# A change to a kernel

A Trainium2 kernel in Tile. Each change is traced through the code before it is run; then its result is given, and at the end why.

## The inputs

From the reference program:

~~~python
D_MODEL = 1024
BATCH = 1
SEQ = 512
DEPTH = 2
CHUNK = 64
N_EVEN = (DEPTH + 1) // 2
N_ODD = DEPTH // 2
EPS = 1e-6
POOL_WINDOWS = (2, 4, 8, 16)
POOL_GROUP = D_MODEL // 8
POOL_WIDTH = POOL_GROUP * len(POOL_WINDOWS)
SC_WIDTH = D_MODEL // 2
SC_GROUPS = 8
CONV_WIDTH = 3
AB_IN = POOL_WIDTH + 3 * SC_WIDTH
AB_OUT = POOL_WIDTH + SC_WIDTH
GLA_HEADS = 4
GLA_DK = D_MODEL // 2
GLA_DV = D_MODEL
GLA_HK = GLA_DK // GLA_HEADS
GLA_HV = GLA_DV // GLA_HEADS
GLA_RANK = 16
GLA_TAU = 16.0
GLA_IN = 2 * GLA_DK + 2 * GLA_DV + GLA_RANK
D_FF = 2816
kernel_name = "hybrid_pool_shortconv_gla_convffn"
_drawn_inputs = setup_inputs
def setup_inputs(seed: int = 0) -> dict:
    key = jax.random.key(seed)
    ks = jax.random.split(key, 24)
    nrm = jax.random.normal
    f = jnp.float32
    return {
        "x": nrm(ks[0], (BATCH, SEQ, D_MODEL), f),
        "mix_norm": 1.0 + 0.02 * nrm(ks[1], (DEPTH, D_MODEL), f),
        "ffn_norm": 1.0 + 0.02 * nrm(ks[2], (DEPTH, D_MODEL), f),
        "ab_w_in": nrm(ks[3], (N_EVEN, D_MODEL, AB_IN), f) * D_MODEL ** -0.5,
        "pool_w": nrm(ks[4], (N_EVEN, len(POOL_WINDOWS), POOL_GROUP, POOL_GROUP), f) * POOL_GROUP ** -0.5,
        "pool_b": 0.02 * nrm(ks[5], (N_EVEN, POOL_WIDTH), f),
        "pool_scale": 1.0 + 0.02 * nrm(ks[6], (N_EVEN, POOL_WIDTH), f),
        "sc_conv_w": nrm(ks[7], (N_EVEN, CONV_WIDTH, SC_WIDTH), f) * CONV_WIDTH ** -0.5,
        "sc_conv_b": 0.02 * nrm(ks[8], (N_EVEN, SC_WIDTH), f),
        "ab_w_out": nrm(ks[9], (N_EVEN, AB_OUT, D_MODEL), f) * AB_OUT ** -0.5,
        "gla_w_in": nrm(ks[10], (N_ODD, D_MODEL, GLA_IN), f) * D_MODEL ** -0.5,
        "gla_w_g2": nrm(ks[11], (N_ODD, GLA_RANK, GLA_DK), f) * GLA_RANK ** -0.5,
        "gla_b_g": 0.1 * nrm(ks[12], (N_ODD, GLA_DK), f),
        "gla_norm": 1.0 + 0.02 * nrm(ks[13], (N_ODD, GLA_HV), f),
        "gla_w_out": nrm(ks[14], (N_ODD, GLA_DV, D_MODEL), f) * GLA_DV ** -0.5,
        "ffn_w_up": nrm(ks[15], (DEPTH, D_MODEL, 2 * D_FF), f) * D_MODEL ** -0.5,
        "ffn_conv_w": nrm(ks[16], (DEPTH, CONV_WIDTH, D_FF), f) * CONV_WIDTH ** -0.5,
        "ffn_conv_b": 0.02 * nrm(ks[17], (DEPTH, D_FF), f),
        "ffn_w_down": nrm(ks[18], (DEPTH, D_FF, D_MODEL), f) * D_FF ** -0.5,
        "final_norm": 1.0 + 0.02 * nrm(ks[19], (D_MODEL,), f),
    }
def setup_inputs(seed=0):
    import zlib
    import numpy as np
    out = dict(_drawn_inputs(seed))
    spreads = {}
    factors = {'ffn_norm': 2.883,
     'pool_b': 3.753,
     'pool_scale': 4.369,
     'sc_conv_b': 4.108,
     'gla_b_g': 3.266,
     'gla_norm': 6.956,
     'ffn_conv_b': 4.32,
     'final_norm': 2.848}
    for name, (base, spread) in spreads.items():
        noise = np.random.default_rng([zlib.crc32(name.encode()), seed]).standard_normal(out[name].shape)
        drawn = base * np.exp(spread * noise) if base else spread * noise
        out[name] = __import__('jax').numpy.asarray(drawn.astype(out[name].dtype))
    for name, factor in factors.items():
        out[name] = (out[name] * factor).astype(out[name].dtype)
    return out
~~~

## The kernel

This version passes the check below. Parts that the changes do not touch are left out, as marked.

~~~python
from contextlib import ExitStack
import concourse.bass as bass
import concourse.tile as tile
from concourse import mybir
from concourse._compat import with_exitstack
F32 = mybir.dt.float32
F32R = mybir.dt.float32r
I32 = mybir.dt.int32
RSQRT_BITS = float(0x5F3759DF)
AF = mybir.ActivationFunctionType
ALU = mybir.AluOpType
P = 128
T = 512
D = 1024
KD = D // P
# ... lines 16 to 18 left out
CHUNK = 64
NCH = T // CHUNK
NTT = T // P
HEADS = 4
EPS = 1e-6
# ... lines 24 to 28 left out
WBLK = 1024
WPITCH = WBLK + 64
SKEW = 19
# ... lines 32 to 35 left out
H = T // 2
HK = KD // 2
QUARTER = HK * P
TILE_ORDER = (0, 4, 1, 5, 2, 6, 3, 7)
UNIT = 1.364
MM = 0.2272
PAIR = 7 * UNIT
PLAIN = 8 * UNIT
NORM = 0.46
PE_AT = {"p1": 0, "p2": 1, "p6": 3, "p5": 5, "p7": 6, "p4": 9, "p3": 11}
LEFT = {
    "p1": ("a1", 0), "p2": ("a1", 1), "p6": ("s2", 0), "p5": ("s31p", 1), "p7": ("s31p", 0), "p4": ("a2", 1),
    "p3": ("a2", 0),
}
DOWN_SEVEN = ("p1", "p2", "p6", "p5", "p7", "p3", "p4")
PE_AT_FIRST = {"p1": 0, "p2": 1, "p3": 2, "p6": 3, "p5": 4, "p7": 7, "p4": 9}
PE_AT_LAST = {"p1": 0, "p2": 1, "p6": 3, "p5": 5, "p7": 6, "p3": 7, "p4": 8}
HD = HK + 2
NPLAIN = NF - 2 * HD
DOWN_K = (5, 5)
DOWN_AT = (0, 5)
EXTRA = 2 * P
DOWN_UNIT = UNIT * HD / HK
EXTRA_AT = {"a1": (0, 0), "s31p": (0, 2), "s2": (1, 0), "a2": (1, 1)}
DOWN_LEFT = [NPLAIN + i for i in range(HK)] + [NF - 4, NF - 3]
DOWN_RIGHT = [NPLAIN + HK + i for i in range(HK)] + [NF - 2, NF - 1]
NDOWN = 4
VLOW = (1.6, 1.6, 1.6, 1.6)
ROWS = (1.6, 0.6, 3.6)
SILU = 5.6
ROOT = 2.2
L31 = (-1.4, -1.4)
# ... lines 68 to 73 stand in the diff
_n = 0
for _name, _w in (
    ("mix0", 8), ("mix1", 8), ("ffn0", 8), ("ffn1", 8), ("fin", 8),
    ("pool_b", 4), ("pool_scale", 4), ("sc_w", 12), ("sc_b", 4),
    ("b_g", 4), ("gnorm", 2),
    ("fw0", 66), ("fw1", 66), ("fb0", 22), ("fb1", 22),
):
    COLS[_name] = _n
    _n += _w
NCOLS = _n
@with_exitstack
def trunk_kernel(ctx, tc, xT, cols, w_first, w_lead, w_ab, w_pool, w_abo, w_vg, w_qk, w_r, w_g2, w_go, w_up, w_dn, w_ds, w_de, out):
    nc = tc.nc
    V, S, G, PE = nc.vector, nc.scalar, nc.gpsimd, nc.tensor
    cp = ctx.enter_context(tc.tile_pool(name="cp", bufs=1))
    big = ctx.enter_context(tc.tile_pool(name="big", bufs=NBIG))
    wp = ctx.enter_context(tc.tile_pool(name="wp", bufs=3))
    wsp = ctx.enter_context(tc.tile_pool(name="wsp", bufs=4))
    hp = ctx.enter_context(tc.tile_pool(name="hp", bufs=2))
    sp = ctx.enter_context(tc.tile_pool(name="sp", bufs=2))
    ps = ctx.enter_context(tc.tile_pool(name="ps", bufs=8, space=bass.MemoryType.PSUM))
    def slot(dt=F32, name="s"):
        return big.tile([P, T], dt, tag="s", name=name)
    stage = {}
    def open_stage(name, bufs=NSIDE):
        if "stack" in stage:
            stage["stack"].close()
        stage["stack"] = ctx.enter_context(ExitStack())
        stage[name] = stage["stack"].enter_context(tc.tile_pool(name=name, bufs=bufs))
    def side(dt=F32, name="s"):
        return stage["side"].tile([P, T], dt, tag="s", name=name)
    open_stage("side")
    def half(name):
        return hp.tile([P, H], F32, tag="h", name=name)
    def bank(name="ps"):
        return ps.tile([P, T], F32, tag="ps", name=name)
    xall = cp.tile([P, KD * T], F32, tag="x", name="xall")
    x3 = xall.rearrange("p (k t) -> p k t", k=KD)
# ... lines 112 to 115 left out
    def col(name, i=0):
        c = COLS[name] + i
        return colt[:, c : c + 1]
    gains = cp.tile([P, KD], F32, tag="gains", name="gains")
    lead = []
    def lead_load(k0, k1):
        raw = wp.tile([P, WBLK], F32, tag="raw", name="raw_lead")[:, : (k1 - k0) * T]
        src = w_lead[k0 - 1 : k1 - 1].rearrange("k p n -> p k n")
# ... lines 124 to 127 left out
    first = wp.tile([P, WBLK], F32, tag="raw", name="raw_lead")[:, : T + KD]
# ... lines 129 to 146 left out
    ones = cp.tile([P, P], F32, tag="ones", name="ones")
# ... lines 148 to 150 left out
    warm_in = sp.tile([P, 1], F32, tag="warm", name="warm_in", bufs=1)
    S.activation(warm_in, ones[:, 0:1], AF.Abs_reciprocal_sqrt)
    warm = ps.tile([P, T], F32, tag="ps", name="warm")
# ... lines 154 to 157 left out
    eps_t = cp.tile([P, 1], F32, tag="eps", name="eps_t")
# ... lines 159 to 161 left out
    ident = cp.tile([P, P], F32, tag="ident", name="ident")
# ... lines 163 to 167 left out
    def f32(ap):
        return ap.bitcast(F32)
# ... lines 170 to 173 left out
        yield from ((j, k0, kt) for k0, kt in zip(DOWN_AT, DOWN_K) for j in range(4))
        yield from ((j, k0, kt) for j in range(4, KD) for k0, kt in zip(DOWN_AT, DOWN_K))
# ... lines 176 to 193 left out
    order = weight_order()
    ready = []
    loads = []
    fetched = [0]
    def fetch_steps():
# ... lines 199 to 202 left out
        raw = wp.tile([P, WBLK], F32, tag="raw", name="raw")[:, :m]
        loads.append(nc.sync.dma_start(raw, src).ins)
        parts = []
        def high():
            parts.append(wsp.tile([P, WPITCH], F32R, tag="hi", name="hi")[:, h0 : h0 + m])
            S.activation(parts[0], raw, AF.Copy)
        def low():
            parts.append(wsp.tile([P, WPITCH], F32R, tag="lo", name="lo")[:, h0 : h0 + m])
            V.tensor_tensor(parts[1], raw, f32(parts[0]), ALU.subtract)
            ready.append([t.rearrange("p (k n) -> p k n", k=kt) for t in parts])
        return high, low
    def fetch():
        high, low = fetch_steps()
        high()
        low()
    def ensure(n):
        while fetched[0] < n:
            fetch()
    def weights():
        while len(ready) <= AHEAD and fetched[0] < NBLOCKS:
            fetch()
        return ready.pop(0)
    pending = []
    done = [0]
    def after(n, fn):
        pending.append((done[0] + n, fn))
    def tick():
        done[0] += 1
        due = [p for p in pending if p[0] <= done[0]]
        for p in due:
            pending.remove(p)
        for p in due:
            p[1]()
    def accumulate(out, wh, wl, ah, al, first=True, last=True, step=None, cut=0, loose=False, each=None):
        n = len(ah)
        if cut:
            accumulate(out, wh, wl, ah[:cut], al[:cut], first, False)
            accumulate(out, wh[:, cut:, :], wl[:, cut:, :], ah[cut:], al[cut:], False, last)
            return
        for i, (w, a) in enumerate(((wh, ah), (wh, al), (wl, ah))):
            for k in range(n):
                PE.matmul(
                    out, w[:, k, :], a[k], start=first and i == 0 and k == 0, stop=last and i == 2 and k == n - 1,
                    skip_group_check=loose,
                )
                if each:
                    each()
            if step:
                step()
    def project(rhs_h, rhs_l, fl, advance=True, cut=0):
        h, l = weights()
        o = bank(fl)
        accumulate(o, h, l, rhs_h, rhs_l, cut=cut)
        if advance:
            tick()
        return o
    def pre_split(k, gname):
        done = S.activation(xh[k], x[k], AF.Copy, scale=col(gname, k))
        V.scalar_tensor_tensor(xl[k], x[k], col(gname, k), f32(xh[k]), ALU.mult, ALU.subtract)
        return done.ins
    def square_acc(k, acc, ts=slice(0, T), queued=False):
        if k == 0 and ts.start == 0:
            S.activation(acc[:, ts], x[0][:, ts], AF.Square)
            return
        sq = slot(name="sq")
        S.activation(sq[:, ts], x[k][:, ts], AF.Square)
        if queued:
            G.dma_start(acc, sq, accum_op=ALU.add)
        else:
            V.tensor_tensor(acc[:, ts], acc[:, ts], sq[:, ts], ALU.add)
    def rsqrt_small(dst, ssum, n, width, between=None):
        v = sp.tile([P, n], F32, tag=f"v{n}", name="v")
        V.tensor_scalar(v, ssum, 1.0 / width, EPS, ALU.mult, ALU.add)
        y = sp.tile([P, n], F32, tag=f"y{n}", name="y")
        S.activation(y, ssum, AF.Abs_reciprocal_sqrt, bias=eps_t, scale=1.0 / width)
# ... lines 278 to 283 left out
    def norm_wide(acc, width, name="rs"):
        ah, al = slot(F32R, "nh"), slot(F32R, "nl")
        y, t, rs = slot(name="ny"), slot(name="nt"), slot(name=name)
        b = []
        def totals():
            b.append(bank("ss"))
            PE.matmul(b[0], ones_r, ah, start=True, stop=False)
            PE.matmul(b[0], ones_r, al, start=False, stop=True)
# ... lines 292 to 301 left out
    def spread_small(y, n):
        b = bank("bc")[:, : n * P]
        for c in range(n):
            PE.matmul(
                b[:, c * P : (c + 1) * P], y[:, c : c + 1].broadcast_to([P, P]), ident, start=True, stop=True
            )
        return b
    def sums(acc, c0=0, n=NTT):
# ... lines 310 to 313 left out
    def norm_rows(acc, first, second):
        y4 = sp.tile([P, NTT], F32, tag="y4", name="y4")
        rs = slot(name="rs")
# ... lines 317 to 320 left out
        acc = []
# ... lines 322 to 333 left out
    def scaled(o, rs, tag):
# ... lines 335 to 337 left out
    lo_t, hi_t = slice(0, H), slice(H, T)
    k1, k2 = range(HK), range(HK, KD)
    def mix_parts(i, gname, minus_gain):
        m = {}
        def scale():
# ... lines 343 to 350 left out
        def sums():
# ... lines 352 to 358 left out
        def high():
            m["h"] = {}
            for n in (1, 0):
                m["h"][n] = slot(F32R, "th")
                S.activation(m["h"][n], m["t"][n], AF.Copy)
        def low():
            parts = {}
            for n in (1, 0):
                lo = slot(F32R, "tl")
                V.tensor_tensor(lo, m["t"][n], f32(m["h"][n]), ALU.subtract)
                parts[n] = m["h"][n], lo
            return parts
        return scale, first_sum, sums, high, low
    def operands(mixed):
        def of_x(ks, ts):
            return [xh[k][:, ts] for k in ks], [xl[k][:, ts] for k in ks]
        def of_mix(n, ts):
            return [mixed[i][n][0][:, ts] for i in k1], [mixed[i][n][1][:, ts] for i in k1]
        return {
            "p1": lambda: of_x(k1, lo_t), "p2": lambda: of_x(k2, lo_t), "p3": lambda: of_x(k2, hi_t),
            "p5": lambda: of_mix(0, lo_t), "p7": lambda: of_mix(0, hi_t),
            "p6": lambda: of_mix(1, lo_t), "p4": lambda: of_mix(1, hi_t),
        }
    events = []
    def at(t, fn):
        events.append((t, len(events), fn))
    planned = (mybir.EngineType.PE, mybir.EngineType.DVE, mybir.EngineType.Activation)
    tail = {}
    def run_plan():
        steps = sorted(events, key=lambda e: e[:2])
        events.clear()
        with tc.manual_schedule(engines=set(planned)):
            for n, (_, _, fn) in enumerate(steps):
# ... lines 392 to 398 stand in the diff
                tail[ins.engine] = ins
    def block(t_load, t_high, t_low):
        steps = []
        at(t_load, lambda: steps.extend(fetch_steps()))
        at(t_high, lambda: steps[0]())
        at(t_low, lambda: steps[1]())
    def seven_weights(src, base, pool, sums, behind=False, lead=None, later=0.0, begin=(26.0, 20.0, 15.4, 9.7), early=0.0, low31=None):
        w = {}
        def load_sum():
            s31 = w["s31"] = stage[pool].tile([P, WBLK], F32, tag="sum", name="s31", bufs=sums)
            part = src[:, None, D : D + QUARTER].broadcast_to([P, 2, QUARTER])
            nc.sync.dma_start(s31.rearrange("p (a n) -> p a n", a=2), part)
        def add_sum():
            part = src.rearrange("p (a n) -> p a n", a=4)[:, 0:4:3, :]
            G.dma_start(w["s31"].rearrange("p (a n) -> p a n", a=2), part, accum_op=ALU.add)
        def load_left():
            w["raw", 0] = wp.tile([P, WBLK], F32, tag="raw", name="raw")
            nc.sync.dma_start(w["raw", 0], src[:, :D])
        def load_right():
            w["raw", 1] = wp.tile([P, WBLK], F32, tag="raw", name="raw")
            nc.sync.dma_start(w["raw", 1][:, QUARTER:], src[:, D + QUARTER :])
        def tiles(kind, wide):
            if wide:
                return wsp.tile([P, WPITCH], F32R, tag=kind, name=kind)[:, SKEW : SKEW + WBLK]
            tag, bufs = "s" + kind[0], 2 if pool == "up" else 1
            return stage[pool].tile([P, T + 64], F32R, tag=tag, name=tag, bufs=bufs)[:, SKEW : SKEW + T]
        def high(name, src, wide=True):
            h = tiles("hi", wide)
            S.activation(h, src(), AF.Copy)
            w[name] = (h, src)
        def low(name, wide=True):
            h, src = w[name]
            lo = tiles("lo", wide)
            V.tensor_tensor(lo, src(), f32(h), ALU.subtract)
            w[name] = (h, lo)
# ... lines 434 to 440 left out
            V.tensor_tensor(s2, w["raw", 0][:, QUARTER:], s2, ALU.subtract)
# ... lines 442 to 464 left out
        for n, (t, step) in enumerate(zip(when, steps)):
            at(base + t + ((0, 0, 1.2, 1.2, 0.6, 0.6)[lead or 0] if 3 <= n <= 6 else later if n == 0 else 0.0) - (early if n < 7 else 0.0), step)
        return w
    def extra_weights(src, base, queued):
        e = {}
        blocks = src.rearrange("p (a n) -> p a n", a=4)
        def load():
            raw = e["raw"] = wp.tile([P, WBLK], F32, tag="raw", name="raw_e")
            if queued:
                nc.sync.dma_start(raw[:, : 2 * EXTRA], src[:, : 2 * EXTRA])
                e["s31"] = raw[:, 2 * EXTRA :].rearrange("p (a n) -> p a n", a=2)
                nc.sync.dma_start(e["s31"], blocks[:, 2:3, :].broadcast_to([P, 2, EXTRA]))
            else:
                nc.sync.dma_start(raw[:, : 3 * EXTRA], src[:, : 3 * EXTRA])
# ... lines 479 to 489 left out
        def sums():
# ... lines 491 to 493 left out
        def part(kind, i, lo, hi):
            if (kind, i) not in e:
                e[kind, i] = wsp.tile([P, WPITCH], F32R, tag=kind, name=f"{kind}_e")[:, SKEW : SKEW + WBLK]
            return e[kind, i][:, lo:hi], e["xe" if i else "raw"][:, lo:hi]
        def high(*args):
            h, raw = part("hi", *args)
            S.activation(h, raw, AF.Copy)
        def low(*args):
            h = part("hi", *args)[0]
            low, raw = part("lo", *args)
            V.tensor_tensor(low, raw, f32(h), ALU.subtract)
        whole, sums_31, left, right = (0, 0, 2 * EXTRA), (0, 2 * EXTRA, WBLK), (1, 0, EXTRA), (1, EXTRA, 3 * EXTRA)
        for t, step in zip(ET if queued else (-10.6, *ET[1:]), (
            load, queued_sum, load_right, lambda: high(*whole), lambda: low(*whole), first_sums, sums,
            lambda: high(*left), lambda: low(*left), lambda: high(*sums_31), lambda: low(*sums_31),
            lambda: high(*right), lambda: low(*right),
        )):
            at(base + t, step)
        return e
    def seven_product(w, b, ops, name, out, first, ts, only=None, low_last=False, extra=None):
        if out not in b:
            b[out] = bank("st" + out)
        piece, side = LEFT[name]
        ks = [slice(side * QUARTER + k * P, side * QUARTER + (k + 1) * P) for k in range(HK)]
        h, lo = [[t[:, c] for c in ks] for t in w[piece]]
        if extra:
            i, c = EXTRA_AT[piece]
            ks = [slice((c + side) * EXTRA + k * P, (c + side) * EXTRA + (k + 1) * P) for k in range(HD - HK)]
            h, lo = [x0 + [extra[e, i][:, c] for c in ks] for x0, e in ((h, "hi"), (lo, "lo"))]
        ah, al = ops[name]()
        for i in range(3) if only is None else (only,):
            wt, a = ((h, ah), (lo, ah), (h, al))[i] if low_last else ((h, ah), (h, al), (lo, ah))[i]
            for k in range(len(a)):
                PE.matmul(
                    b[out][:, ts], wt[k], a[k],
                    start=first and i == 0 and k == 0, stop=i == 2 and k == len(a) - 1,
                    skip_group_check=True,
                )
# ... lines 532 to 541 left out
        def part(n, ks, first, last):
            if first:
                o[n] = (bank(name), *ready.pop(0))
            out, h, lo = o[n]
            accumulate(out, h[:, ks, :], lo[:, ks, :], y_h[ks], y_l[ks], first, last, loose=True)
        for ks, first in ((slice(0, 6), True), (slice(6, KD), False)):
# ... lines 548 to 558 left out
        parts = [mix_parts(i, gname, minus) for i in range(HK)]
        sq = {}
        def outputs(n, j, e):
            def low():
                V.scalar_tensor_tensor(xl[j], x[j], col(gname, j), f32(xh[j]), ALU.mult, ALU.subtract)
            def square():
                sq[n] = acc if n == 0 else slot(name="sq")
                S.activation(sq[n], x[j], AF.Square)
                if 0 < n < KD - 1 and n != 2:
                    G.dma_start(acc if n % 2 else sq[2], sq[n], accum_op=ALU.add)
# ... lines 569 to 592 left out
    def ffn(l, acc, mixed, finish, ahead, halves_last=False):
        rs, norm = norm_wide(acc, D)
# ... lines 595 to 608 left out
        def seven(j, base):
            b, q = {}, {}
            w = seven_weights(w_up[l, j], base, "up", 3, j <= 3, j if j < 6 else None, 0.8 if j in (6, 7) else 0.0)
            def product(*args):
                if not rhs:
                    rhs.update(operands(mixed))
                seven_product(w, b, rhs, *args)
            def keep(dst):
                S.activation(dst, b["x"][:, :H], AF.Copy)
# ... lines 618 to 631 left out
            ):
                apart = j in (0, NF - 1)
                if apart and name == "p3":
                    out, first = "w", True
                when = PE_AT_FIRST if j == 0 else PE_AT_LAST if j == NF - 1 else PE_AT
                t = base + when[name] * UNIT + (NORM if j == 0 and when[name] > 4 else 0.0)
                for i in range(3) if j == 0 and name in ("p2", "p3") else (None,):
                    wait = 1.5 * UNIT if (name, i) == ("p2", 2) else (i or 0) * UNIT / 3
                    at(t + wait, lambda a=(name, out, first, ts, i, j == 0 and name in ("p2", "p3")): product(*a))
            late = UNIT + NORM if j == 0 else 0.0
# ... lines 642 to 645 left out
            after = base + PAIR + (NORM + 1.6 if j == 0 else NORM + 0.5 if j == 1 else 0.0)
# ... lines 647 to 655 left out
        def split_m():
            j = len(mh)
            pool = stage["dn"] if j < NDOWN // 2 else big
            mh.append(pool.tile([P, T], F32R, tag="s", name="mh"))
            ml.append(pool.tile([P, T], F32R, tag="s", name="ml"))
            split(mh[j], ml[j], ms[j])
        mixed_m = {}
        def mix_m(i, t):
# ... lines 664 to 674 left out
            def sums():
# ... lines 676 to 685 left out
            def tb_part():
                h, lo = (xh[HK + i], xl[HK + i]) if i < HK else (slot(F32R, "eh"), slot(F32R, "el"))
                split(h, lo, ms[DOWN_RIGHT[i]])
                mixed_m["p6", i] = h[:, hi_t], lo[:, hi_t]
                mixed_m["p4", i] = h[:, lo_t], lo[:, lo_t]
            at(t, low_part)
            at(t + 0.4, right_part)
            at(t + 1.1, sums)
            at(t + 3.4, ta_part)
            at(t + 4.0, tb_part)
        for t, part in zip((5.9, 6.3, 7.99 * UNIT, 11.5, 12.0, 12.7, 13.4, 14.1), norm):
            at(t, part)
        def gelu_table():
            ready_in = sp.tile([P, 1], F32, tag="warm", name="warm", bufs=1)
# ... lines 700 to 702 left out
        base = 5 * UNIT
# ... lines 704 to 706 left out
        base -= PAIR
        at(base + 5.6, lambda: open_stage("dn", NDOWN))
        for t in (5.8, 6.6, 8.0, 10.3, 10.9, 14.5, 15.2, 16.4, 17.6, 18.3):
            at(base + t, split_m)
        for i in range(HD):
            mix_m(i, base + MIXT[i])
        o, late, ops = {}, {}, {}
        def down(j, k0, kt):
            h, lo = ready.pop(0)
            first = j not in o
            if j not in o:
                o[j] = bank("dn")
            accumulate(o[j], h, lo, mh[k0 : k0 + kt], ml[k0 : k0 + kt], first, k0 + kt == NPLAIN, loose=True)
        def down_half(half, k0, kt):
            if half == 0:
                late[k0] = ready.pop(0)
            h, lo = late[k0]
            ts = slice(half * H, half * H + H)
            if k0 == 0:
                o["half"] = bank("dn")
            accumulate(
                o["half"][:, :H], h, lo,
# ... lines 729 to 739 stand in the diff
                b["yz"] = o.get(2 * p)
                out, first, ts = {
                    "p1": ("x", True, lo_t), "p2": ("yz", False, lo_t), "p6": ("x", False, lo_t),
# ... lines 743 to 755 stand in the diff
            at(base + 3 * DOWN_UNIT + 0.1, lambda: keep("kk", hi_t))
            at(base + 4 * DOWN_UNIT + 0.2, lambda: add_p5("kk"))
            at(base + 5 * DOWN_UNIT + 0.1, lambda: keep("uu", hi_t))
            at(base + 5 * DOWN_UNIT + 0.6, lambda: add_p5("uu"))
            at(base + 7 * DOWN_UNIT + 0.1, lambda: keep("uu", lo_t))
            return q
        def add_x(j, out, ts=slice(0, T), queued=False):
            V.tensor_tensor(out, out, rs[:, ts], ALU.mult)
            if queued:
                G.dma_start(x[j], out, accum_op=ALU.add)
            else:
                V.tensor_tensor(x[j][:, ts], out, x[j][:, ts], ALU.add)
        def free_left(p):
            kk = parts[p]["kk"]
            V.tensor_tensor(kk, o[2 * p], kk, ALU.add)
        def add_right(p, queued=False):
# ... lines 772 to 782 stand in the diff
        def plain_down(j, n=None):
            nonlocal t
            while blocks and n != 0 and (blocks[0][0] == j or (j == 0 and blocks[0][0] < 4)):
                jj, k0, kt = blocks.pop(0)
# ... lines 787 to 798 stand in the diff
            t += 7 * DOWN_UNIT
        def done_left(p, then):
            at(t - 1.8, lambda: free_left(p))
            at(then + (2.3 if p < HK - 1 else -1.1), lambda: add_x(2 * p, parts[p]["kk"], queued=False))
            at(then + (4.0 if p < HK - 1 else 0.9), lambda: finish(2 * p))
        def done_right(p, t):
            queued = False
            at(t, lambda: add_right(p, queued))
            at(t + (8.6 if queued else 3.3 if p < HK - 1 else 2.4), lambda: finish(2 * p + 1))
        plain_down(0)
        plain_down(4)
# ... lines 810 to 835 stand in the diff
        run_plan()
    acc = slot(name="acc")
    pus = [bank("pu") for g in range(4)]
    parts = {}
    def lead_split(n):
        raw, k0, k1 = lead[n]
        hi = wsp.tile([P, WPITCH], F32R, tag="hi", name="hi_lead")[:, : (k1 - k0) * T]
        lo = wsp.tile([P, WPITCH], F32R, tag="lo", name="lo_lead")[:, : (k1 - k0) * T]
        if n < 2:
            for c in (slice(0, 2 * P), slice(2 * P, T)):
                V.tensor_copy(hi[:, c], raw[:, c])
            for c in (slice(0, 2 * P), slice(2 * P, T)):
                V.tensor_tensor(lo[:, c], raw[:, c], f32(hi[:, c]), ALU.subtract)
        else:
            split(hi, lo, raw)
        for k in range(k0, k1):
            parts[k] = [t[:, (k - k0) * T : (k - k0 + 1) * T] for t in (hi, lo)]
    def lead_x(k):
        S.activation(xh[k], x[k], AF.Copy, scale=gains[:, k : k + 1])
        V.scalar_tensor_tensor(xl[k], x[k], gains[:, k : k + 1], f32(xh[k]), ALU.mult, ALU.subtract)
    def lead_products(k):
        for i, (w, a) in enumerate(((0, xh), (0, xl), (1, xh)) if k == 2 else ((0, xh), (1, xh), (0, xl))):
            for g in range(4):
                PE.matmul(
                    pus[g], parts[k][w][:, g * P : (g + 1) * P], a[k],
                    start=k == 0 and i == 0, stop=k == KD - 1 and i == 2,
                )
    with tc.manual_schedule(engines=set(planned)):
        V.tensor_copy(gains, first[:, :KD])
# ... lines 865 to 887 left out
        rs, norm = norm_wide(acc, D)
        for step in norm[:2]:
# ... lines 890 to 925 left out
    pw_raw = wp.tile([P, WBLK], F32, tag="raw", name="raw_pw")[:, : 4 * P]
# ... lines 927 to 944 left out
    acc = slot(name="acc")
# ... lines 946 to 955 left out
    acc = total[0]
# ... lines 957 to 984 left out
    rs = slot(name="rs")
# ... lines 986 to 1011 left out
        S.activation(e, e, AF.Exp, scale=-1.0)
    def log_gate2(h):
        e = heads[h]["e"]
        S.activation(e, e, AF.Ln, bias=1.0)
# ... lines 1016 to 1035 left out
        S.activation(bc, bc, AF.Exp, scale=1.0 / 16.0)
        S.activation(ek, ek, AF.Exp, scale=1.0 / 16.0)
# ... lines 1038 to 1066 left out
    wide = [P, NTT, CHUNK]
# ... lines 1068 to 1109 left out
        high, low = heads[h]["att"]
# ... lines 1111 to 1116 left out
        high, low = [t[:, : T - P] for t in heads[h]["kt"]]
# ... lines 1118 to 1126 left out
        kt = q.pop("kt")
# ... lines 1128 to 1146 left out
    def out_norm(h, t, root=2.2):
# ... lines 1148 to 1187 left out
        def high():
            y_h[i] = slot(F32R, "yh")
            S.activation(y_h[i], sil[i], AF.Copy)
        def low():
            y_l[i] = slot(F32R, "yl")
            V.tensor_tensor(y_l[i], sil[i], f32(y_h[i]), ALU.subtract)
# ... lines 1194 to 1196 left out
    def mix_in_plan(i, t, last=4.2):
        scale, _, sums, high, low = mix_parts(i, "mix1", minus_gain)
# ... lines 1199 to 1217 left out
    first = True
    for b, (n, ks) in enumerate(zip(VG_COLS, VG_K)):
        k0 = 0
        for i, kt in enumerate(ks):
# ... lines 1222 to 1247 left out
    def pair(src, kind, h, between=None, early=0.0, begin=(26.0, 20.0, 15.4, 9.7), calm=None, low31=None):
# ... lines 1249 to 1252 left out
        left, right = ("q", "k") if kind == "qk" else ("r", "n")
        def product(name):
            if not pair_ops:
                pair_ops.update(operands(mixed))
            out, first, ts = {
                "p1": ("x", True, lo_t), "p2": ("yz", True, lo_t), "p6": ("x", False, lo_t),
                "p5": ("z", True, lo_t), "p7": ("x", False, lo_t), "p3": ("yz", False, hi_t),
                "p4": ("x", False, lo_t),
            }[name]
            seven_product(w, b, pair_ops, name, out, first, ts)
        def keep(tile, ts):
            if tile not in q:
                q[tile] = slot(name=tile)
            S.activation(q[tile][:, ts], b["x"][:, lo_t], AF.Copy)
        def add_p5(tile):
            V.tensor_tensor(q[tile][:, hi_t], b["z"][:, lo_t], q[tile][:, hi_t], ALU.add)
# ... lines 1269 to 1297 left out
        else:
            late = 1.5 if h == 2 else 0.15
# ... lines 1300 to 1317 left out
    def head_out(h, root=2.2):
# ... lines 1319 to 1354 left out
    pair(w_r, "r", 2, early=3.4)
    head_gates(1, 4.5, 1.5)
    pair(w_r, "r", 3, {1: (lambda: head_rows(2),), 5: (lambda: head_rows(3),)}, 1.2, (20.0, 14.5, 13.0, 9.0), 1)
    head_gates(2, -5.0, 1.5)
    head_gates(3, 3.0, 1.5)
    for i in range(2):
        block(t - 9.5 + 2.5 * i, t - 6.0 + 3.5 * i, t - 4.8 + 4.0 * i)
    run_plan()
    acc = slot(name="acc")
    open_stage("up")
# ... lines 1365 to 1443 stand in the diff
            V.tensor_scalar(res[1], to[c][1], y2[:, c : c + 1], None, ALU.mult)
# ... lines 1445 to 1456 stand in the diff
    k = w.shape[0] // P
    b = w.shape[1] // n
    return w.reshape(k, P, b, n).transpose(2, 1, 0, 3).reshape(b, P, k * n)
def kernel(**inputs):
    import numpy as np
    import concourse.bacc as _bacc
    from concourse.bass_utils import run_bass_kernel_spmd as _run
    a = {k: np.asarray(v) for k, v in inputs.items()}
    def chunks(v):
        return v.reshape(-1, P).T
    cols = np.concatenate(
# ... lines 1468 to 1471 left out
        axis=1,
    )
    gw = a["gla_w_in"][0]
    vg = np.concatenate([gw[:, 1024:1280], gw[:, 3072:3088], gw[:, 1280:2048]], axis=1).reshape(KD, P, VG)
    parts, c0 = [], 0
    for n, ks in zip(VG_COLS, VG_K):
        k0 = 0
        for kt in ks:
            parts.append(vg[k0 : k0 + kt, :, c0 : c0 + n].transpose(1, 0, 2).reshape(P, kt * n))
            k0 += kt
        c0 += n
    g2 = np.zeros((STACK, T), a["gla_w_g2"].dtype)
# ... lines 1484 to 1489 left out
    host = {
# ... lines 1491 to 1495 left out
        "w_pool": a["pool_w"][0].transpose(1, 0, 2).reshape(P, 4 * P),
        "w_abo": _blocks(a["ab_w_out"][0], P),
        "w_vg": np.concatenate(parts, axis=1),
        "w_qk": np.concatenate([_blocks(gw[:, :512], P), _blocks(gw[:, 512:1024], P)], axis=2),
        "w_r": _blocks(gw[:, 2048:3072], P).reshape(HEADS, 2, P, D).transpose(0, 2, 1, 3).reshape(HEADS, P, 2 * D),
        "w_g2": g2,
        "w_go": _blocks(a["gla_w_out"][0], P),
        "w_up": np.stack(up),
        "w_dn": np.stack([_blocks(a["ffn_w_down"][l][: NPLAIN * P], P) for l in range(2)]),
        "w_ds": np.stack([
            _blocks(a["ffn_w_down"][l][NPLAIN * P : NPLAIN * P + D], P).reshape(HK, 2, P, D).transpose(0, 2, 1, 3).reshape(HK, P, 2 * D)
            for l in range(2)
        ]),
        "w_de": np.stack([
            _blocks(a["ffn_w_down"][l][NPLAIN * P + D :], P).reshape(HK, 2, P, 4 * P).transpose(0, 2, 1, 3).reshape(HK, P, 8 * P)
# ... lines 1511 to 1513 left out
    nc = _bacc.Bacc("TRN2", target_bir_lowering=False, num_devices=1, dynamic_dma_scratch_size=2048)
    arrays, args = {}, []
    for name, v in host.items():
        v = np.ascontiguousarray(v)
        arrays[f"in_{name}"] = v
        args.append(nc.dram_tensor(f"in_{name}", v.shape, mybir.dt.from_np(v.dtype), kind="ExternalInput").ap())
    for i, (shape, dtype) in enumerate(_OUTS):
        dt = mybir.dt.from_np(np.dtype(dtype))
        args.append(nc.dram_tensor(f"out_{i}", shape, dt, kind="ExternalOutput").ap())
    with tile.TileContext(nc) as tc:
# ... lines 1524 to 1528 stand in the diff
~~~

## The check

Each version is built for the chip and then run in the instruction-level simulator with its race detector on. The run must end, and the outputs must be finite and agree with the reference within bounds. A version can fail by a data race, a semaphore race, a deadlock, NaN or inf, wrong values, a read of memory that it has not written, or a refusal by the build. The simulator fills memory that was never written with NaN and refuses most reads of bytes that still belong to an earlier tile. Tile gives a tile its slot at its first write; tiles of one tag take their slots in the order in which the code first writes them, while other ready work may be reordered; a deadlock over slots is found when the kernel is built.

## Change 1, to the kernel above

~~~diff
--- before.py
+++ after.py
@@ -68,6 +68,10 @@
 KEYS = 1.6
 GATE = 3.0
 MIXL = 5.8
+HALF_AT = ((12.1, 5.2, 4.0), (13.0, 5.2, 4.0))
+LEFT_AT = 4.5
+SPREAD = 5
+TURNED = 3
 MIXT = (19.6, 25.3, 31.0, 36.7, 42.4, 48.1)
 ET = (-16.0, -11.5, -9.0, -3.2, -1.7, 0.0, 0.7, 2.2, 2.25, 2.4, 4.4, 5.3, 7.6)
 COLS = {}
@@ -392,7 +396,7 @@
                 with ExitStack() as order:
                     for ins in tail.values() if n < 40 else ():
                         order.enter_context(tc.issue_after(ins))
-                    fn()
+                    print('EV',n,round(_,2),fn.__qualname__,fn.__code__.co_firstlineno) if _>-1e9 else 0; fn()
         tail.clear()
         for ins in nc.cur_bb.bb.instructions:
             if ins.engine in planned:
@@ -729,11 +733,11 @@
                 [m[:, ts] for m in mh[k0 : k0 + kt]], [m[:, ts] for m in ml[k0 : k0 + kt]],
                 k0 == 0, k0 + kt == NPLAIN, each=tick,
             )
-        def down_seven(p, base):
+        def down_seven(p, base, in_halves=False):
             w = seven_weights(w_ds[l, p], base, "dn", 2, begin=(23.5, 15.5, 11.0, 6.2))
             extra = extra_weights(w_de[l, p], base, p == 0)
             b, q = {}, {}
-            def product(name):
+            def product(name, only=None):
                 if not ops:
                     for n in LEFT:
                         ops[n] = lambda n=n: [[mixed_m[n, i][e] for i in range(HD)] for e in range(2)]
@@ -743,13 +747,15 @@
                     "p5": ("z", True, lo_t), "p7": ("x", False, lo_t), "p3": ("yz", False, hi_t),
                     "p4": ("x", False, lo_t),
                 }[name]
-                seven_product(w, b, ops, name, out, first, ts, extra=extra)
+                seven_product(w, b, ops, name, out, first, ts, only, extra=extra)
             def keep(tile, ts):
                 if tile not in q:
                     q[tile] = slot(name=tile)
                 S.activation(q[tile][:, ts], b["x"][:, lo_t], AF.Copy)
             def add_p5(tile):
                 V.tensor_tensor(q[tile][:, hi_t], b["z"][:, lo_t], q[tile][:, hi_t], ALU.add)
+            if in_halves:
+                return q, b, product, keep, add_p5
             for n, name in enumerate(DOWN_SEVEN):
                 at(base + n * DOWN_UNIT, lambda name=name: product(name))
             at(base + 1 * DOWN_UNIT + 0.1, lambda: keep("kk", lo_t))
@@ -772,11 +778,63 @@
             uu = parts[p]["uu"]
             V.tensor_tensor(uu, o[2 * p + 1], uu, ALU.subtract)
             add_x(2 * p + 1, uu, queued=queued)
-        def early_right(p):
-            j = 2 * p + 1
-            q = parts[p]
-            V.tensor_tensor(q["uu"], q["uu"], rs, ALU.mult)
-            V.tensor_tensor(x[j], x[j], q["uu"], ALU.subtract)
+        def last_pair(p, base):
+            left, right = 2 * p, 2 * p + 1
+            q, b, product, keep, add_p5 = down_seven(p, base, True)
+            now = base
+            def step(us, fn):
+                nonlocal now
+                at(now, fn)
+                now += us
+            def half_block(n, half):
+                k0, kt = DOWN_AT[n], DOWN_K[n]
+                if half == 0:
+                    block(*(now - d for d in HALF_AT[n]))
+                step(1.5 * kt * MM, lambda: down_half(half, k0, kt))
+            def left_half(ts):
+                kk = q["kk"][:, ts]
+                V.tensor_tensor(kk, o[left][:, ts], kk, ALU.add)
+                add_x(left, kk, ts)
+            def right_low():
+                uu = q["uu"][:, lo_t]
+                V.tensor_tensor(uu, b["x"][:, lo_t], rs[:, lo_t], ALU.mult)
+                V.tensor_tensor(x[right][:, lo_t], x[right][:, lo_t], uu, ALU.subtract)
+            def right_high():
+                uu = q["uu"][:, hi_t]
+                V.tensor_tensor(uu, uu, rs[:, hi_t], ALU.mult)
+                V.tensor_tensor(x[right][:, hi_t], x[right][:, hi_t], uu, ALU.subtract)
+            step(DOWN_UNIT, lambda: product("p1"))
+            at(now + 0.1, lambda: keep("kk", lo_t))
+            at(now + 3.0, lambda: finish("table"))
+            step(DOWN_UNIT, lambda: product("p2"))
+            at(now + LEFT_AT, lambda: left_half(lo_t))
+            at(now + LEFT_AT + 1.6, lambda: finish("left", lo_t))
+            step(DOWN_UNIT, lambda: product("p6"))
+            at(now + 0.1, lambda: keep("kk", hi_t))
+            half_block(0, 0)
+            step(DOWN_UNIT, lambda: product("p7"))
+            at(now + 0.1, lambda: keep("uu", hi_t))
+            half_block(1, 0)
+            at(now + 0.1, lambda: add_x(right, o["half"][:, :H], lo_t))
+            step(DOWN_UNIT, lambda: product("p4"))
+            at(now + 0.1, right_low)
+            at(now + 1.0, lambda: finish("right"))
+            step(DOWN_UNIT, lambda: product("p5"))
+            at(now + 0.1, lambda: add_p5("kk"))
+            at(now + 0.1, lambda: add_p5("uu"))
+            at(now + 0.4, right_high)
+            step(DOWN_UNIT / 3, lambda: product("p3", 0))
+            step(0.9, lambda: finish("sums"))
+            for i in (1, 2):
+                step(DOWN_UNIT / 3, lambda i=i: product("p3", i))
+            at(now + 0.1, lambda: left_half(hi_t))
+            at(now + 0.1, lambda: finish("left", hi_t))
+            at(now - 0.01, lambda: after(SPREAD, lambda: finish("spread")))
+            half_block(0, 1)
+            at(now + 0.1, lambda: finish("scale", (0, 2, 4)))
+            half_block(1, 1)
+            at(now + 0.4, lambda: add_x(right, o["half"][:, :H], hi_t))
+            at(now + 0.5, lambda: finish("end"))
         t = base + 9 * UNIT
         blocks = list(down_blocks())
         parts = {}
@@ -787,12 +845,8 @@
                 n = n and n - 1
                 first = t < base + 9.5 * UNIT
                 block(t - (16.0 if jj < 6 else 13.0), t - (9.3 if first else 8.0 if jj == 5 else 6.0 if jj < 5 else 5.2), t - (7.0 if first else 6.5 if jj == 5 else 4.5 if jj < 5 else 4.0))
-                if halves_last and jj == KD - 1:
-                    at(t, lambda a=(0, k0, kt): down_half(*a))
-                    t += 1.5 * kt * MM
-                else:
-                    at(t, lambda a=(jj, k0, kt): down(*a))
-                    t += 3 * kt * MM
+                at(t, lambda a=(jj, k0, kt): down(*a))
+                t += 3 * kt * MM
         def sevens(p):
             nonlocal t
             parts[p] = down_seven(p, t)
@@ -810,26 +864,19 @@
         plain_down(5)
         order = ((6, 0), (6, 1), (6, 1), (7, 2))
         for p, (j, n) in enumerate(order):
+            if halves_last and p == HK - 1:
+                last_pair(p, t)
+                break
             sevens(p)
             gap = 1.5 * n * NPLAIN * MM if p < HK - 1 else 0.0
             done_left(p, t + gap)
             if p < HK - 1:
                 done_right(p, t + gap + 4.9)
-            elif halves_last:
-                at(t + 0.5, lambda: early_right(p))
             else:
                 for i in range(KD - 2):
                     at(t - 2.6 + 1.25 * i, lambda i=i: pre_split(i, "mix1"))
             plain_down(j, n)
-        if halves_last:
-            at(t, lambda: add_x(KD - 1, o["half"][:, :H], lo_t))
-            at(t, lambda: finish(KD - 1, 0))
-            for k0, kt in zip(DOWN_AT, DOWN_K):
-                at(t, lambda a=(1, k0, kt): down_half(*a))
-                t += 1.5 * kt * MM
-            at(t, lambda: add_x(KD - 1, o["half"][:, :H], hi_t))
-            at(t, lambda: finish(KD - 1, 1))
-        else:
+        if not halves_last:
             done_right(HK - 1, t + 0.3)
         for i in range(ahead):
             block(t - 8.0 + 2 * i, t - 6.0 + 2.5 * i, t - 4.5 + 2.5 * i)
@@ -1365,79 +1412,61 @@
     ready_in = sp.tile([P, 1], F32, tag="warm", name="warm", bufs=1)
     tc.keep_in_program_order(S.activation(ready_in, ones[:, 0:1], AF.Abs_reciprocal_sqrt))
     mixed = mix_out("go", "ffn1", acc, 2, 2)
-    squares = []
+    squares, half_squares = [], {}
     first_out = out[0]
     second_out = out[1].rearrange("(t a) b -> t (a b)", a=KD // 2)
-    tokens, factors = [], []
-    def last(j, half=None):
-        if not squares:
-            squares.append(slot(name="acc"))
-        acc = squares[0]
-        if half is None:
-            square_acc(j, acc)
-            S.activation(x[j], x[j], AF.Copy, scale=col("fin", j))
-            if j == KD - 2:
-                table = sp.tile([P, 1], F32, tag="warm", name="warm", bufs=1)
-                S.activation(table, ones[:, 0:1], AF.Abs_reciprocal_sqrt)
-            return
-        ts = slice(half * 256, half * 256 + 256)
-        sq = slot(name="sq")[:, :256]
-        S.activation(sq, x[j][:, ts], AF.Square)
-        y2 = sp.tile([P, 2], F32, tag="y2", name="y2")
-        b = []
-        def part(i, t):
-            if not b:
-                b.append(bank("ss"))
+    lo_t, hi_t = slice(0, T // 2), slice(T // 2, T)
+    scaled = {}
+    def totals(pieces):
+        b = bank("ss")
+        for i, t in enumerate(pieces):
             for c in range(2):
                 PE.matmul(
-                    b[0][:, c : c + 1], t[:, c * P : (c + 1) * P], ones[:, 0:1],
-                    start=i == 0 and c == 0, stop=i == 1, skip_group_check=True,
+                    b[:, c : c + 1], t[:, c * P : (c + 1) * P], ones[:, 0:1],
+                    start=i == 0 and c == 0, stop=i == len(pieces) - 1, skip_group_check=True,
                 )
-        def root():
-            y = sp.tile([P, 2], F32, tag="v2", name="y")
-            t = sp.tile([P, 2], F32, tag="t2", name="t")
-            S.activation(y, b[0][:, :2], AF.Abs_reciprocal_sqrt, bias=eps_t, scale=1.0 / D)
-            V.scalar_tensor_tensor(t, b[0][:, :2], D * EPS, y, ALU.add, ALU.mult)
-            V.scalar_tensor_tensor(t, t, -0.5 / D, y, ALU.mult, ALU.mult)
-            V.scalar_tensor_tensor(y2, t, 1.5, y, ALU.add, ALU.mult)
-        if half == 0:
-            S.activation(x[j][:, ts], x[j][:, ts], AF.Copy, scale=col("fin", j))
-            def both():
-                part(0, acc[:, ts])
-                part(1, sq)
-                root()
-            def spread():
-                tokens.append(spread_small(y2, 2))
-                factors.append(y2)
-                scale_first((0,))
-            after(14, both)
-            after(23, spread)
-            return
-        xf = slot(name="xf")[:, :256]
-        V.tensor_scalar(xf, x[j][:, ts], col("fin", j), None, ALU.mult)
-        scale_first((2, 4))
+        return b
+    def root(b):
+        y2 = sp.tile([P, 2], F32, tag="y2", name="y2")
+        y = sp.tile([P, 2], F32, tag="v2", name="y")
+        t = sp.tile([P, 2], F32, tag="t2", name="t")
+        S.activation(y, b[:, :2], AF.Abs_reciprocal_sqrt, bias=eps_t, scale=1.0 / D)
+        V.scalar_tensor_tensor(t, b[:, :2], D * EPS, y, ALU.add, ALU.mult)
+        V.scalar_tensor_tensor(t, t, -0.5 / D, y, ALU.mult, ALU.mult)
+        V.scalar_tensor_tensor(y2, t, 1.5, y, ALU.add, ALU.mult)
+        return y2
+    def square(j, ts):
+        if j not in half_squares:
+            half_squares[j] = slot(name="sq")
+        sq = half_squares[j][:, ts]
+        S.activation(sq, x[j][:, ts], AF.Square)
+        return sq
+    def gained(j, ts):
+        S.activation(x[j][:, ts], x[j][:, ts], AF.Copy, scale=col("fin", j))
+    def scale_first(ks):
+        b = scaled["tokens"]
+        for k in ks:
+            o3 = x3[:, k : k + 2, lo_t]
+            V.tensor_tensor(o3, o3, b[:, None, : T // 2].broadcast_to([P, 2, T // 2]), ALU.mult)
+            nc.sync.dma_start(first_out[k * P : (k + 2) * P, :].rearrange("(a p) t -> p a t", p=P), o3)
+    def last_half():
+        j = KD - 1
+        sq = square(j, hi_t)
+        xf = slot(name="xf")[:, : T // 2]
+        V.tensor_scalar(xf, x[j][:, hi_t], col("fin", j), None, ALU.mult)
+        scale_first((KD - 2,))
         to = [[bank("to") for e in range(2)] for c in range(2)]
         def turn(k):
             for c in range(2):
-                at = ts.start + c * P
+                at = hi_t.start + c * P
                 src = xf[:, c * P : (c + 1) * P] if k == j else x[k][:, at : at + P]
                 PE.transpose(to[c][k // 4][:, k % 4 * P : k % 4 * P + P], src, ident)
-        for k in range(5):
+        for k in range(TURNED):
             turn(k)
-        part(0, acc[:, ts])
-        part(1, sq)
-        first_rows = bank("tf")
-        for c in range(2):
-            for k in range(KD - 2, KD):
-                PE.transpose(first_rows[:, (2 * c + k - KD + 2) * P :][:, :P], x[k][:, c * P : (c + 1) * P], ident)
-        for k in range(5, KD):
+        sums = totals((squares[0][:, hi_t], half_squares[KD - 2][:, hi_t], sq))
+        for k in range(TURNED, KD):
             turn(k)
-        root()
-        first = slot(name="first")
-        for c in range(2):
-            cs = slice(2 * c * P, 2 * c * P + 2 * P)
-            S.activation(first[:, cs], first_rows[:, cs], AF.Copy, scale=factors[0][:, c : c + 1])
-        nc.sync.dma_start(first_out[D - 2 * P :, :].rearrange("(c p) n -> p c n", c=2), first.rearrange("p (c n) -> p c n", c=2))
+        y2 = root(sums)
         for c in range(2):
             res = [slot(name="res") for e in range(2)]
             S.activation(res[0], to[c][0], AF.Copy, scale=y2[:, c : c + 1])
@@ -1445,12 +1474,32 @@
             for e in range(2):
                 queue = nc.scalar if c and not e else nc.sync
                 queue.dma_start(second_out[c * P : (c + 1) * P, e * T : (e + 1) * T], res[e])
-    def scale_first(ks):
-        ts, b = slice(0, 256), tokens[0]
-        for k in ks:
-            o3 = x3[:, k : k + 2, ts]
-            V.tensor_tensor(o3, o3, b[:, None, :256].broadcast_to([P, 2, 256]), ALU.mult)
-            nc.sync.dma_start(first_out[k * P : (k + 2) * P, :].rearrange("(a p) t -> p a t", p=P), o3)
+    def last(what, arg=None):
+        if not squares:
+            squares.append(slot(name="acc"))
+        acc = squares[0]
+        if what == "table":
+            table = sp.tile([P, 1], F32, tag="warm", name="warm", bufs=1)
+            S.activation(table, ones[:, 0:1], AF.Abs_reciprocal_sqrt)
+        elif what == "left":
+            sq = square(KD - 2, arg)
+            if arg == lo_t:
+                V.tensor_tensor(acc[:, arg], acc[:, arg], sq, ALU.add)
+            gained(KD - 2, arg)
+        elif what == "right":
+            square(KD - 1, lo_t)
+            gained(KD - 1, lo_t)
+        elif what == "sums":
+            scaled["y2"] = root(totals((acc[:, lo_t], half_squares[KD - 1][:, lo_t])))
+        elif what == "spread":
+            scaled["tokens"] = spread_small(scaled["y2"], 2)
+        elif what == "scale":
+            scale_first(arg)
+        elif what == "end":
+            last_half()
+        else:
+            square_acc(what, acc)
+            S.activation(x[what], x[what], AF.Copy, scale=col("fin", what))
     ffn(1, acc, mixed, last, 0, True)
 _OUTS = [((2, D, T // 2), "float32")]
 def _blocks(w, n):
@@ -1524,5 +1573,4 @@
         trunk_kernel(tc, *args)
     r = _run(nc, [arrays], core_ids=[0])
     o = r.results[0]["out_0"]
-    first = np.concatenate([o[0][: D - 2 * P].T, o[0][D - 2 * P :]], axis=1)
-    return np.concatenate([first, o[1].reshape(T // 2, D)])[None]
+    return np.concatenate([o[0].T, o[1].reshape(T // 2, D)])[None]
~~~

### Trace

1. The diff, hunk by hunk.
   - Constants: `HALF_AT`, `LEFT_AT`, `SPREAD`, `TURNED` are added.
   - `run_plan`: a `print` before `fn()`.
   - `down_seven`: `in_halves` returns its closures early; `product` takes `only`.
   - `early_right` goes; `last_pair` comes. It touches `o["half"]`, `q["kk"]`, `q["uu"]`, PSUM tag "ps", and through `block` the `wp` tag "raw" and the `wsp` tags "hi" and "lo" (`bufs=4`).
   - `plain_down` loses its half branch; the `order` loop calls `last_pair(p, t)` and breaks; the old tail goes.
   - `last` is rewritten as an event-named finisher with `totals`, `root`, `square`, `gained`, `scale_first`, `last_half`.
   - Host: the first half is now `o[0].T`.

2. The print. In `for n, (_, _, fn)`, `_` ends as the event index, an int, so `round(_,2)` works. The printed events are lambdas or nested functions, which have `__code__`. It issues no instruction.

3. Is `last_pair` reached? `ffn(1, acc, mixed, last, 0, True)` sets `halves_last`, and at p = 3 = `HK - 1` the loop calls it. `plain_down` has by then served j up to 6, so the next two blocks in weight order are those of j = 7, k0 = 0 and 5.

4. PE order. `DOWN_UNIT` is 1.364*6/4 = 2.046; a half block is 1.5*5*0.2272 = 1.704. Relative to `base`: p1 0, p2 2.05, p6 4.09, half(0,0) 6.14, p7 7.84, half(1,0) 9.89, p4 11.59, p5 13.64, p3 in three parts from 15.69 with "sums" between, then half(0,1) and half(1,1).

5. Do the algebraic pieces survive the new order? "x" holds p1 when `kk` lo is kept, p1+p6 when `kk` hi is kept at 6.24, p1+p6+p7 when `uu` hi is kept at 9.99 before p4 at 11.59, and the full sum when `right_low` reads it at 13.74. p5 sits in "z" before both `add_p5`. p3 adds to `o[6]` hi with `first` False. These equal the old combinations `kk` and `uu`. Closed.

6. Finisher order. `finish("right")` is at 14.64, after `right_low` and after `add_x(right, o["half"]...)` at 11.69. "sums" at 16.37 reads `acc` lo and `half_squares[7]` lo, both written earlier. "spread" fires on the fifth `tick` of half(0,1), from `each=tick`; "scale" is at an event after that `down_half`. `last_half` uses `half_squares[KD - 2][:, hi_t]` from `finish("left", hi_t)`. Names are written before their reads. `scaled = {}` rebinds the name of an earlier function `scaled(o, rs, tag)`; whether `ffn` calls it stands in left-out lines.

7. Weight lifetimes, the new part. Formerly both halves of j = 7 ran after all seven products. Now `down_half(0, ...)` does `late[k0] = ready.pop(0)`, and half 1 reads `h, lo = late[k0]` again at the very end; `half_block` calls `block` only for `half == 0`. So the tiles of block 0 live from about 0.94 (high, 6.14 − 5.2) to half(0,1), and those of block 1 from 4.69 (9.89 − 5.2) to half(1,1). Each is `wsp.tile([P, WPITCH], F32R, tag="hi")`.

8. Who else takes tag "hi" in `wsp`? `extra_weights` makes two: i = 0 first written at −3.2, i = 1 at 2.2 (`ET`). `EXTRA_AT` places a1 and s31p in tile 0, s2 and a2 in tile 1. `seven_weights` makes `wide` ones: a piece read at both sides covers `side * QUARTER + ...` up to 1024 columns, while the narrow tile has T = 512. By `LEFT`, a1 (p1, p2), s31p (p5, p7) and a2 (p4, p3) are read at both sides, so they need the wide tile; s2 fits the narrow one. The creation calls are left out, but a narrow tile cannot hold these three.

9. Does four slots suffice? Last readers in the new PE order:
   - a1: p2, freed near 4.09.
   - extra 0: p5, since p5 reads s31p's extra columns.
   - extra 1: p3, through a2.
   - s31p: p5.
   - a2: p3.
   - block 0 and block 1: the half 1 products, after p3.
   
   When p4 must run, a2, extra 1, block 0, block 1, extra 0 and s31p must all be held: a2 and extra 1 are read by p4 itself, both blocks have been read once and will be read again, and s31p with extra 0 is still due in p5, which now comes after p4. That is six tiles of one tag against `wsp` `bufs=4`. Without s31p it would still be five.

10. Could the older order have had the same load? `DOWN_SEVEN` runs p5 and p7 before p3 and p4, so s31p and extra 0 were dead before the a2 products, and the plain blocks were consumed afterwards. The peak there was at most s31p, extra 0, extra 1 and a2: four. The new count differs because p5 moved behind p4 and two blocks are held throughout.

11. Can reordering escape it? The PE, DVE and Activation engines run in `tc.manual_schedule`, so PE follows the event order. By hand: slots fill with a1, extra 0, block 0, extra 1. a1's slot, freed after p2, goes to one of s31p or block 1. If to s31p, the ScalarE write of block 1 needs a slot: the earliest release among extra 0, block 0, extra 1, s31p is p5. But PE must run half(1,0), which reads block 1, before p5. If block 1 takes the slot first, s31p finds none: p7 needs s31p, and extra 0, block 0, extra 1 and block 1 are all held past p7. Either order closes a cycle. Tag "lo" has the same count.

12. Remaining places. `scale_first` multiplies SBUF x by a PSUM broadcast, one PSUM input on VectorE, which the Trainium skill's PSUM page allows. `add_x` writes fp32 in place to PSUM, also allowed there. The host's `o[0].T` matches `first_out` of [D, 256], all eight chunks of which `scale_first((0,2,4))` and `scale_first((KD - 2,))` write. No earlier fault is met.

13. Weighing. The arithmetic and the finisher order hold. The slot demand on `wsp` tags "hi" and "lo" does not: six simultaneously live tiles against four slots, on every order that the fixed PE sequence permits. The cycle is between the ScalarE write waiting for a slot and the PE products that would release one only after reading that write. The forecast is a deadlock over slots, found at the build, before any value is computed. The reservation is the left-out creation lines of s31p and a2.

Verdict before the run: it deadlocks (chance of passing: 7 in 100).

### Result

The version deadlocked.

~~~text
DeadlockException: Deadlock detected!
Tile hi_11815 (needed by I-11816, InstActivation from kernel.py::431) is waiting for a slot of tag 'hi' (without tag= or offset=, a tile's tag is its name) of pool 'wsp' (bufs=4); all of that tag's slots are held by hi_11735, hi_11762, hi_e_11722, hi_e_11786.
If the tiles on a line above must be live at the same time, raise bufs= for their tag or give some of them another tag.
  line 1572, in kernel: with tile.TileContext(nc) as tc:
~~~

## Trying a fix

Steps 7 to 11 found it: hi_11815 waits in `S.activation(h, src(), AF.Copy)`, likely for a2. The two hi_e tiles are extra 0 and extra 1; hi_11735 and hi_11762 are likely s31p and block 0. All four `wsp` slots are held, and p5, which would free s31p and extra 0, stands behind p4, which reads a2.

~~~diff
--- before.py
+++ after.py
@@ -69,5 +69,5 @@
 GATE = 3.0
 MIXL = 5.8
-HALF_AT = ((12.1, 5.2, 4.0), (13.0, 5.2, 4.0))
+HALF_AT = ((12.1, 3.9, 2.0), (13.0, 3.6, 2.0))
 LEFT_AT = 4.5
 SPREAD = 5
@@ -812,20 +812,20 @@
             step(DOWN_UNIT, lambda: product("p6"))
             at(now + 0.1, lambda: keep("kk", hi_t))
-            half_block(0, 0)
             step(DOWN_UNIT, lambda: product("p7"))
             at(now + 0.1, lambda: keep("uu", hi_t))
-            half_block(1, 0)
-            at(now + 0.1, lambda: add_x(right, o["half"][:, :H], lo_t))
-            step(DOWN_UNIT, lambda: product("p4"))
-            at(now + 0.1, right_low)
-            at(now + 1.0, lambda: finish("right"))
             step(DOWN_UNIT, lambda: product("p5"))
             at(now + 0.1, lambda: add_p5("kk"))
             at(now + 0.1, lambda: add_p5("uu"))
             at(now + 0.4, right_high)
-            step(DOWN_UNIT / 3, lambda: product("p3", 0))
+            step(DOWN_UNIT, lambda: product("p4"))
+            at(now + 0.1, right_low)
+            half_block(0, 0)
+            half_block(1, 0)
+            at(now + 0.1, lambda: add_x(right, o["half"][:, :H], lo_t))
+            at(now + 0.6, lambda: finish("right"))
+            for i in (0, 1):
+                step(DOWN_UNIT / 3, lambda i=i: product("p3", i))
             step(0.9, lambda: finish("sums"))
-            for i in (1, 2):
-                step(DOWN_UNIT / 3, lambda i=i: product("p3", i))
+            step(DOWN_UNIT / 3, lambda: product("p3", 2))
             at(now + 0.1, lambda: left_half(hi_t))
             at(now + 0.1, lambda: finish("left", hi_t))
~~~

With p7 and p5 ahead of p4 and the half blocks, s31p and extra 0 die before the blocks need slots; extra 1, a2 and the two blocks then make four. The block splits wait only for p5, and `keep("kk", hi_t)`, which p7 needs, precedes them on ScalarE. "right" still precedes "sums". No SBUF is added. The remaining risks are left-out split times, slots of `big` with the longer-lived half squares, and a second fault that the deadlock hid; a pass is more likely than not. Chance of passing: 72 in 100.

The patched version gave wrong values.

~~~text
output 0 (1, 512, 1024): relative error 1.557e-01 (under 2e-2 is asked for); farthest at (0, 278, 838): 1.9538379907608032 for -5.36876916885376
~~~

### A second try, on top of the first

The deadlock is gone, and the wrong values come from the first patch itself. Column 838 lies in chunk 6 and token 278 in the upper half, so `left_half(hi_t)` is wrong. That patch removed `half_block(0, 0)` from between p6 and p7. `keep("kk", hi_t)` stands at `now + 0.1` = 6.24, but p7 now starts at `now` = 6.14 and adds into the same "x". Program order therefore copies p1 + p6 + p7 instead of p1 + p6. The repair must put that copy after p6 and before p7. Moving the copy is enough and leaves the slot order alone. At the other copies a product that does not write "x" stands between the additions to it: p2 at `keep("kk", lo_t)`, p5 at `keep("uu", hi_t)`; `right_low` follows the last addition to "x".

~~~diff
--- before.py
+++ after.py
@@ -811,5 +811,5 @@
             at(now + LEFT_AT + 1.6, lambda: finish("left", lo_t))
             step(DOWN_UNIT, lambda: product("p6"))
-            at(now + 0.1, lambda: keep("kk", hi_t))
+            at(now - 0.01, lambda: keep("kk", hi_t))
             step(DOWN_UNIT, lambda: product("p7"))
             at(now + 0.1, lambda: keep("uu", hi_t))
~~~

The copy's event at 6.13 follows p6 at 4.09 and precedes p7 at 6.14, so `kk` high holds p1 + p6 and p7 waits for the ScalarE read. The block 0 split stands at 8.38, behind the copy, so no new slot cycle arises. The slot order that built in the last run is otherwise the same. The remaining risk is a second wrong term that the larger error hid; the recount of all seven products finds none. Chance of passing: 94 in 100.

The patched version passed the check.

The patched version passes, though it was not run on a chip. The deadlock is cured by keeping at most four tiles live. The pass confirms the copy before p7; the shifts in `HALF_AT` and of "sums" were not tested alone. It gives up interleaving the half blocks with p7, p4 and p5. The first try's "which p7 needs" was false: in that patch p7 preceded `keep("kk", hi_t)`. Assigning tiles to s31p and a2 guessed at left-out lines.

## Why change 1 failed

The code's `bufs=4` for `wsp` decides it: with PE and ScalarE in a fixed order, no write may wait for a slot that only a later product frees, when an earlier product needs that write or one behind it. Before the change, p5 and p7 preceded p3 and p4, and the two blocks kept for a second half were first read only after all seven products.

The second fault came from the first try. A copy of a running sum in "x" must stand in program order after the last product that it must hold and before the first that it must leave out. Change 1 itself kept that order, because a half block lay between p6 and p7.

On the chip side, the first fault ends in the ordering of the instructions, so no program results from it.

On a chip. The build stops while the instructions are being ordered, so no program exists and nothing reaches a chip.

The trace in hindsight. Steps 7 to 9 decided it: six tiles against four slots at p4. The conclusion of step 11 holds, but its cases do not fit the message. The waiting write stands in `seven_weights`, not in a block's `high`, and is likely that of a2, which was never tried there. Its opening fill puts s31p after extra 1, while both held `hi` tiles precede the second `hi_e` tile. Steps 8 and 10 rested on left-out creation lines. Step 10 holds as a count of what must live: the plain block whose high stands 5.2 before `t`, near 9.1, could wait for p7, because no product before its own needed it. Step 5 holds for change 1, but the gap from its copy at 6.24 to p7 at 7.84 in step 4 was a margin that the half block supplied; with that block moved, p7 started at 6.14 and the values went wrong. Step 6's doubt over `scaled = {}` is settled: the deadlock is raised at the `with tile.TileContext(nc) as tc:` line, after `ffn` had been traced.

To carry over. When a change holds operands across later products or reorders those products, list the live tiles of each pool tag at every product and compare with `bufs`, since engines in a fixed order cannot step around a waiting write. When a repair moves products, recheck that each copy of a running sum still stands after the last addition that it must hold and before the first that it must leave out.
